# A change to a kernel

A Trainium2 kernel in raw Bass. Each change is traced through the code before it is run; then its result is given, and at the end why.

## The inputs

From the reference program:

~~~python
D_MODEL = 2048
BATCH = 1
SEQ = 128
DEPTH = 1
DEC_BATCH = 1
DEC_SEQ = 512
PAST_LEN = 256
GRID_W = 64
N_HEADS = 16
N_KV_HEADS = 4
HEAD_DIM = 128
Q_GROUP = N_HEADS // N_KV_HEADS
ATTN_WIDTH = N_HEADS * HEAD_DIM
KV_WIDTH = N_KV_HEADS * HEAD_DIM
WINDOW = 128
BLOCK = 128
CONV_WIDTH = D_MODEL // 2
CONV_KERNEL = 31
N_EXPERTS = 16
D_EXPERT = D_MODEL // 2
EC_FACTOR = 2
ROPE_BASE = 10000.0
EPS = 1e-6
N_MOD = 6
NEG = -1e30
SPLITS = (2 * CONV_WIDTH,
          2 * CONV_WIDTH + ATTN_WIDTH,
          2 * CONV_WIDTH + ATTN_WIDTH + KV_WIDTH,
          2 * CONV_WIDTH + ATTN_WIDTH + 2 * KV_WIDTH,
          2 * CONV_WIDTH + ATTN_WIDTH + 2 * KV_WIDTH + D_MODEL)
IN_COLS = 2 * CONV_WIDTH + ATTN_WIDTH + 2 * KV_WIDTH + 2 * D_MODEL
kernel_name = "hybrid_diffusion_conformer_swa_ec_step"
_drawn_inputs = setup_inputs
def setup_inputs(seed: int = 0) -> dict:
    key = jax.random.key(seed)
    ks = jax.random.split(key, 32)
    f32 = jnp.float32
    nrm = lambda k, shp, s: jax.random.normal(k, shp, f32) * s
    D = D_MODEL
    return {
        "x_prompt": nrm(ks[0], (BATCH, SEQ, D), 1.0),
        "x_sample": nrm(ks[1], (DEC_BATCH, DEC_SEQ, D), 1.0),
        "c": nrm(ks[2], (DEC_BATCH, D), 1.0),
        "cache_k": nrm(ks[3], (DEC_BATCH, DEPTH, PAST_LEN, N_KV_HEADS, HEAD_DIM), 1.0),
        "cache_v": nrm(ks[4], (DEC_BATCH, DEPTH, PAST_LEN, N_KV_HEADS, HEAD_DIM), 1.0),
        "c_ctx": nrm(ks[5], (D,), 1.0),
        "w_ada": nrm(ks[6], (DEPTH, D, N_MOD * D), 0.5 * D ** -0.5),
        "b_ada": nrm(ks[7], (DEPTH, N_MOD * D), 0.01),
        "norm1_g": 1.0 + nrm(ks[8], (DEPTH, D), 0.01),
        "w_in": nrm(ks[9], (DEPTH, D, IN_COLS), D ** -0.5),
        "conv_dw": nrm(ks[10], (DEPTH, CONV_KERNEL, CONV_WIDTH), CONV_KERNEL ** -0.5),
        "conv_dw_b": nrm(ks[11], (DEPTH, CONV_WIDTH), 0.01),
        "conv_ln_g": 1.0 + nrm(ks[12], (DEPTH, CONV_WIDTH), 0.01),
        "conv_ln_b": nrm(ks[13], (DEPTH, CONV_WIDTH), 0.01),
        "w_conv_out": nrm(ks[14], (DEPTH, CONV_WIDTH, D), CONV_WIDTH ** -0.5),
        "attn_sink": nrm(ks[15], (DEPTH, N_HEADS), 0.5),
        "w_attn_out": nrm(ks[16], (DEPTH, ATTN_WIDTH, D), ATTN_WIDTH ** -0.5),
        "w_out": nrm(ks[17], (DEPTH, D, D), D ** -0.5),
        "norm2_g": 1.0 + nrm(ks[18], (DEPTH, D), 0.01),
        "w_router": nrm(ks[19], (DEPTH, D, N_EXPERTS), D ** -0.5),
        "b_router": nrm(ks[20], (DEPTH, N_EXPERTS), 0.01),
        "w_exp_gate": nrm(ks[21], (DEPTH, N_EXPERTS, D, D_EXPERT), D ** -0.5),
        "w_exp_up": nrm(ks[22], (DEPTH, N_EXPERTS, D, D_EXPERT), D ** -0.5),
        "w_exp_down": nrm(ks[23], (DEPTH, N_EXPERTS, D_EXPERT, D), D_EXPERT ** -0.5),
        "final_norm_g": 1.0 + nrm(ks[24], (D,), 0.01),
    }
def setup_inputs(seed=0):
    import zlib
    import numpy as np
    out = dict(_drawn_inputs(seed))
    spreads = {}
    factors = {'cache_k': 6.151,
     'cache_v': 5.115,
     'b_ada': 4.327,
     'norm1_g': 5.971,
     'conv_dw_b': 8.0,
     'conv_ln_g': 8.0,
     'conv_ln_b': 8.0,
     'attn_sink': 8.0,
     'norm2_g': 8.0,
     'b_router': 8.0,
     'final_norm_g': 5.661}
    for name, (base, spread) in spreads.items():
        noise = np.random.default_rng([zlib.crc32(name.encode()), seed]).standard_normal(out[name].shape)
        drawn = base * np.exp(spread * noise) if base else spread * noise
        out[name] = __import__('jax').numpy.asarray(drawn.astype(out[name].dtype))
    for name, factor in factors.items():
        out[name] = (out[name] * factor).astype(out[name].dtype)
    return out
~~~

## The kernel

This version passes the check below. Parts that the changes do not touch are left out, as marked.

~~~python
import concourse.bass as bass
from concourse import mybir
from concourse.alu_op_type import AluOpType as ALU
F32 = mybir.dt.float32
F32R = mybir.dt.float32r
U32 = mybir.dt.uint32
ACT = mybir.ActivationFunctionType
AX = mybir.AxisListType.X
ds = bass.ds
D = 2048
KT = D // 128
NL = 512
NC = 128
N = NL + NC
PAST = 256
NH, NKV, HD = 16, 4, 128
GROUP = NH // NKV
CW = D // 2
CT = CW // 128
TAPS = 31
PAD = TAPS // 2
NE = 16
FT = (D // 2) // 128
CAPL, CAPC = 2 * NL // NE, 2 * NC // NE
CAP = CAPL + CAPC
# ... lines 26 to 28 left out
HALF = N // 2
ZW = PAD + NL + 2 * PAD + NC + PAD
CO = ZW - 2 * PAD
UNIT = 2048
RAW, SPL = 4, 2
A1, QN, GN, SN, TN, CN, ON = 2 * KT, 24, 16, 32, 16, 8, 16
# ... lines 35 to 40 left out
KH = KT // 2
PAIRS = (QN + GN - NKV) // 2
PLAIN = NKV // 2
FAST = PAIRS - PLAIN
FIRST = 4 * PLAIN
MM_ALL = FIRST + 7 * FAST
# ... lines 47 to 49 left out
G_O = G_C + CN
G_E = G_O + ON
CREDIT = SPL
CONDW = 62
SLOTS = CAP
PIECES = 2 * KT + 2 * FT
EU = PIECES // 2
ERING = 12
# ... lines 58 to 66 left out
    at = first + stride * k
    return at % RAW, at // RAW + i * (body * stride // RAW)
def build(nc, a, out):
    def sem(name):
        return nc.alloc_semaphore(name)
    base = 16512
    X0 = base
    R0 = X0 + 2 * KT * N * 4
    S0 = R0 + RAW * UNIT * 4
    Y0 = S0 + 2 * SPL * UNIT * 4
    Z0 = 229344
    names = {}
    def at(name, shape, dtype, offset):
        offset = (offset + 31) // 32 * 32
        names[name] = nc.alloc_sbuf_tensor_at(name, shape, dtype, offset=offset)
        size = 4
        for x in shape[1:]:
            size *= x
        assert offset + size <= Z0, (name, offset + size)
        return names[name], offset + size
# ... lines 87 to 122 left out
    nrm, _ = at("nrm", [128, 4, 8], F32, o - 2 * N * 4)
# ... lines 124 to 126 left out
    att8, _ = at("att8", [128, 8, N], F32, o)
# ... lines 128 to 156 left out
    t3s, _ = at("t3s", [128, KH, HALF], F32, R0)
    t3lo, o = at("t3lo", [128, KH, HALF], F32R, R0)
    t1hi, o = at("t1hi", [128, KH, HALF], F32R, o)
    t1s, _ = at("t1s", [128, KH, HALF], F32, o)
    t1lo, o = at("t1lo", [128, KH, HALF], F32R, o)
    t2hi, o = at("t2hi", [128, KH, HALF], F32R, o)
    t2s, _ = at("t2s", [128, KH, HALF], F32, o)
# ... lines 164 to 166 left out
    hls, _ = at("hls", [128, KT, N], F32, X0 + KT * N * 4)
    assert o <= Z0
    alo, o = at("alo", [128, CT, N], F32R, Y0)
    ahi, o = at("ahi", [128, CT, N], F32R, Y0 + CT * ZW * 4)
# ... lines 171 to 175 left out
    ls1, _ = at("ls1", [128, 672], F32, Y0 + CT * ZW * 4)
    ls2, _ = at("ls2", [128, 672], F32, Y0 + CT * ZW * 4 + 2688)
    ls3, _ = at("ls3", [128, 672], F32, Y0 + CT * ZW * 4 + 2 * 2688)
    lq, _ = at("lq", [128, 2, 672], F32, Y0 + CT * ZW * 4 + 3 * 2688)
    ON0 = Y0 + 2 * CT * N * 4 + (CT * ZW - CT * N) * 4
    gscrow, o = at("gscrow", [128, 2, D], F32, Y0)
# ... lines 182 to 186 left out
    cprod, _ = at("cprod", [128, 2, NE, KT], F32, o - N * 4)
# ... lines 188 to 190 left out
    shslot, o = at("shslot", [SLOTS, D], F32, ON0)
    g2slot, o = at("g2slot", [SLOTS, D], F32, o)
# ... lines 193 to 200 left out
    lgt, o = at("lgt", [128, 256], F32, Y0)
    lg5, o = at("lg5", [128, 5, NE], F32, o)
    sm5b, o = at("sm5b", [128, 5], F32, o)
    rs16, o = at("rs16", [128, 5, 16], F32, o)
    work, o = at("work", [16, N], F32, o)
# ... lines 206 to 211 stand in the diff
    ysl, o = at("ysl", [SLOTS, D], F32, o)
    hid, o = at("hid", [SLOTS, 512], F32, o)
# ... lines 214 to 219 stand in the diff
    ering, o = at("ering", [128, ERING, UNIT], F32, X0)
    assert o == R0 + 2 * UNIT * 4
    ehi, o = at("ehi", [128, AHEAD, UNIT], F32R, o)
# ... lines 223 to 229 stand in the diff
    ps = nc.alloc_psum_tensor("ps", [128, 2, 512], F32)
    pt = nc.alloc_psum_tensor("pt", [128, 2, 512], F32)
    def dr(name, shape):
        return nc.dram_tensor(name, shape, F32).ap()
# ... lines 234 to 236 left out
    zr_d = dr("glu_rows", [CT, 128, N])
# ... lines 238 to 241 left out
    acc_d = dr("tokens_acc", [N, D])
    z_d = dr("tokens_z", [N, ROW])
    raw_loaded = [sem(f"raw_loaded{i}") for i in range(RAW)]
    raw_freed = [sem(f"raw_freed{i}") for i in range(RAW)]
# ... lines 246 to 251 left out
    slot_loaded = [sem(f"slot_loaded{i}") for i in range(ERING)]
# ... lines 253 to 274 left out
    attn_loaded, attn_hi, attn_lo = (*q_loaded, kv_loaded, values_loaded), sem("attn_hi"), sem("attn_lo")
# ... lines 276 to 278 left out
    ln_act, ln_hi, ln_lo = sem("ln_act"), sem("ln_hi"), sem("ln_lo")
    ml_loaded = [sem("ml_loaded0"), sem("ml_loaded1")]
    mix_sum, mix_hi, mix_lo = sem("mix_sum"), sem("mix_hi"), sem("mix_lo")
# ... lines 282 to 285 left out
    rt_loaded, wrg_made, cst_sum, cst_mm = sem("rt_loaded"), sem("wrg_made"), sem("cst_sum"), sem("cst_mm")
    post_tr, post_mm, x_turned, z_turned = sem("post_tr"), sem("post_mm"), sem("x_turned"), sem("z_turned")
    acc_stored, z_stored = [sem("acc_stored0"), sem("acc_stored1")], [sem("z_stored0"), sem("z_stored1")]
    sq_mm, rstd_stored = sem("sq_mm"), sem("rstd_stored")
    lgt_made = sem("lgt_made")
    rt_pe, rt_vec, rt_act = sem("rt_pe"), sem("rt_vec"), sem("rt_act")
    ex_hi, ex_lo, ex_mm = sem("ex_hi"), sem("ex_lo"), sem("ex_mm")
    xe_loaded, xe_made = sem("xe_loaded"), sem("xe_made")
# ... lines 294 to 300 stand in the diff
    kept, zrow_stored, zt_loaded = sem("kept"), [sem("zrow_stored0"), sem("zrow_stored1")], sem("zt_loaded")
    blk_loaded, b12_loaded = slot_loaded[4:8], kept
    fin_tr, fin_act, fin_vec, fin_c = st_mm, sp_hi, sp_lo, combined
    fin_scaled, fin_sq, fin_root = s_made, e1_made, t_hi
    fin_stored = sem("fin_stored")
    passed = sem("passed")
    SEGS = [(0, 0, 0, HALF), (HALF, 1, 0, NL - HALF), (NL, 1, NL - HALF, HALF)]
    def used_slot(n):
        return 16 if n < 4 else 16 * PAIRS if n < 8 else 0
    def att_steps():
        return [(h, j) for h in range(GROUP) for j in range(NL // 128 + 1)]
    STEPS = att_steps()
    NS = len(STEPS)
    CUT = [min(3 * k, NS) for k in range(US + 1)]
    ON_MM = CREDIT + QN + GN + SN + TN + 2 * CN
    ROLE = (0, 0, None, 2, 1, 3, 0)
# ... lines 317 to 322 left out
    def half(form, hi):
# ... lines 324 to 327 left out
    def made(form, k):
        if form[0] == "B":
            return half(form, False)[:, k, :].bitcast(F32)
        return {"T1": t1s, "T2": t2s, "T3": t3s, "T4": hls[:, 0:KH, HALF:N]}[form][:, k, :]
    def banks(v):
        return (pu[:, 3, 0:HALF], ps[:, 0, 0:HALF], ps[:, 1, 0:HALF]) if v % 2 else tuple(
            pu[:, c, 0:HALF] for c in range(3))
# ... lines 335 to 337 left out
    def sync_program(sp):
        def load(src, slot, use, first=False):
            if not first:
                sp.wait_ge(raw_freed[slot], 2 * use)
            sp.dma_start(raw[:, slot, :], src).then_inc(raw_loaded[slot], 16)
        sp.dma_start(cond[:, :, :], a["cond"]).then_inc(cond_loaded, 16)
        for c in range(4):
            sp.dma_start(xin[:, 4 * c:4 * c + 4, :], a["x"][:, 4 * c:4 * c + 4, :]).then_inc(slot_loaded[c], 16)
        for d in range(2):
            sp.dma_start(wfirst[:, d, :], a["w_in"][d]).then_inc(first_loaded[d], 16)
        for j in range(A1):
            load(a["w_ada"][ada_of(j)], *ada_use(j), first=j < RAW)
        for d in (2, 3):
            load(a["w_in"][d], *raw_use(G_Q, 1, U, 0, d))
        def load_block(u, b, at_):
            d, h = NKV + 2 * u + b // 2, b % 2
            sp.dma_start(blk[at_], a["w_in"][d][:, KH * 128 * h:KH * 128 * h + KH * 128]).then_inc(blk_loaded[at_], 16)
        sp.wait_ge(h_lo, KT)
        for u in range(PLAIN + 1):
            for n, b in enumerate((0, 2, 1, 3)):
                if u:
                    sp.wait_ge(sp_lo, 4 * (u - 1) + n + 1)
                load_block(u, b, b)
        for v in range(1, FAST):
            sp.wait_ge(sp_lo, product(v - 1, 3) + 1)
            load_block(PLAIN + v, 0, place(v, 0))
            sp.wait_ge(sp_lo, product(v - 1, 4) + 1)
            sp.wait_ge(s_made, 4 * v)
            load_block(PLAIN + v, 2, place(v, 2))
            sp.wait_ge(sp_lo, product(v - 1, 5) + 1)
            load_block(PLAIN + v, 3, 3)
            sp.wait_ge(sp_lo, product(v - 1, 6) + 1)
            load_block(PLAIN + v, 1, place(v, 1))
        sp.wait_ge(st_mm, product(FAST - 1, 2) + 1)
        for i in range(SN // US):
            for k in range(US):
                slot, use = raw_use(G_S, 3, US, i, k)
                load(a["w_in"][i * US + (QN + GN + k)], slot, use)
                for b in range(2):
                    at_ = G_S + 3 * k + 1 + b
                    if i == 0 and k == 0 and b == 1:
                        sp.wait_ge(st_mm, product(FAST - 1, 3) + 1)
                    load(a["w_ada"][i * (2 * US) + (A1 + 2 * k + b)], at_ % RAW, at_ // RAW + i * (3 * US // RAW))
        for name, first, n in (("w_attn_out", G_T, TN), ("w_conv_out", G_C, CN), ("w_out", G_O, ON)):
            with sp.Fori(0, n // U) as i:
                for k in range(U):
                    load(a[name][i * U + k], *raw_use(first, 1, U, i, k))
        def expert_unit(e, j):
            sp.dma_start(ering[:, (j + LEAD) % ERING, :],
                         a["w_experts"][e * EU + j]).then_inc(slot_loaded[(j + LEAD) % ERING], 16)
        for j in range(EU):
            if j < ERING - LEAD:
                sp.wait_ge(raw_freed[j], 2 * ((G_E + RAW - 1 - j) // RAW))
            if j == ERING - LEAD:
                sp.wait_ge(dense_mm, ON_MM + ON)
            if j == ERING:
                sp.wait_ge(xe_loaded, 16)
            if j >= ERING:
                sp.wait_ge(ex_lo, j - ERING + 1)
            expert_unit(0, j)
        with sp.Fori(1, NE) as e:
            for j in range(EU):
# ... lines 400 to 417 stand in the diff
        pool.memset(ident[:, :], 0.0).then_inc(const_made, 1)
        pool.memset(ones[:, :], 1.0 / D).then_inc(const_made, 1)
        pool.memset(condw[:, :, :], 0.0).then_inc(const_made, 1)
# ... lines 421 to 449 left out
        for n, src in enumerate((hhi, hlo)):
# ... lines 451 to 490 left out
        for m in range(CT):
            if m == CT - 1:
                pool.wait_ge(st_mm, product(FAST - 1, 4) + 1)
                pool.wait_ge(sp_lo, product(FAST - 1, 5) + 1)
                pool.wait_ge(s_made, 4 * FAST)
                load_keys(0)
                load_values(0)
                pool.wait_ge(st_mm, product(FAST - 1, 5) + 1)
# ... lines 499 to 505 left out
        for b in range(2):
            pool.wait_ge(zrow_stored[b], 16 * (CT // 2))
# ... lines 508 to 516 left out
        for m in range(KT // 2):
            if m >= 4:
                pool.wait_ge(attn_lo, 2 * (m - 3))
# ... lines 520 to 523 left out
        pool.wait_ge(attn_lo, KT)
# ... lines 525 to 545 left out
        pool.dma_start(wr[:, :, :], a["w_router"]).then_inc(rt_loaded, 16)
# ... lines 547 to 549 left out
        pool.wait_ge(mix_lo, KT)
        pool.dma_start(brow[:, :], a["b_router"].rearrange("e o -> (e o)").partition_broadcast(128)).then_inc(rt_loaded, 16)
        for dst, first in ((shslot, 0), (g2slot, 64)):
            for s, p0, p1 in ((0, 0, CAPL), (1, CAPL, SLOTS)):
# ... lines 554 to 556 left out
        for t in range(ON):
            cols = slice(128 * t, 128 * t + 128)
            if t + 3 < ON:
# ... lines 560 to 563 left out
            pool.dma_start(acc_d[:, cols].rearrange(tok, p=128), xst[:, t % 2, :, :]).then_inc(acc_stored[t % 2], 16)
            pool.wait_ge(z_turned, t + 1)
            pool.dma_start(z_d[:, cols].rearrange(tok, p=128), zst[:, t % 2, :, :]).then_inc(z_stored[t % 2], 16)
        pool.wait_ge(rt_vec, RV_RSTD)
        pool.dma_start(z_d[:, D:ROW].rearrange(tok, p=128), rs16[:, :, :]).then_inc(rstd_stored, 16)
        def gather(e):
            pool.indirect_dma_start(xe[:, :], None, z_d[:, :],
                                    bass.IndirectOffsetOnAxis(ap=idx_all[:, e:e + 1], axis=0)).then_inc(xe_loaded, 16)
        def scatter(e):
            pool.indirect_dma_start(acc_d[:, :], bass.IndirectOffsetOnAxis(ap=idx_all[:, e:e + 1], axis=0), ysl[:, :],
                                    None, compute_op=ALU.add).then_inc(y_added, 16)
        for b in range(2):
            pool.wait_ge(z_stored[b], 16 * (ON // 2))
            pool.wait_ge(acc_stored[b], 16 * (ON // 2))
# ... lines 578 to 583 stand in the diff
                gather(e + 1)
            if e:
                pool.wait_ge(y_added, 16 * e)
            pool.sem_inc(y_free, 1)
# ... lines 588 to 601 stand in the diff
    RV_TOP = RV_AFF + 3 * (CAPL // 8) - 1 + 3 * (CAPC // 8) - 1 + 2
    RV_END = RV_TOP + 2
    def tensor_program(pe):
        def ada_unit(slot, use, u, bank, read=None):
            pe.wait_ge(raw_loaded[slot], 16 * (use + 1))
# ... lines 607 to 618 left out
        def dense(d, p, dk, pk, hi, lo, k0, k1, off, kts):
            for kt in range(k0, k1):
                w = off + kt * 128
                for c in range(2):
                    o = pu[:, 2 * pk + c, 0:HALF]
                    cols = slice(c * HALF, c * HALF + HALF)
                    nc.tensor.matmul(o, whi[:, dk, w:w + 128], hi[:, kt, cols], start=kt == 0, stop=False)
                    nc.tensor.matmul(o, whi[:, dk, w:w + 128], lo[:, kt, cols], start=False, stop=False)
                    last = nc.tensor.matmul(o, wlo[:, dk, w:w + 128], hi[:, kt, cols], start=False,
# ... lines 628 to 788 left out
        def opening(c, k0, k1):
            for at_ in range(k0, k1):
# ... lines 791 to 793 left out
                w, cols, o = slice(128 * kt, 128 * kt + 128), slice(c * HALF, c * HALF + HALF), pu[:, c, 0:HALF]
# ... lines 795 to 799 left out
        for i in range(SN // US):
            for k in range(US):
# ... lines 802 to 810 left out
                if i == 0 and k == 0:
                    opening(0, 0, KH)
                    pe.wait_ge(combined, 5 * FAST)
# ... lines 814 to 845 left out
        for t in range(TN):
            d = D_T + t
            dense_start(d, d)
            for kt in range(KT):
                if t == 0:
                    pe.wait_ge(attn_hi, kt + 1)
                    pe.wait_ge(attn_lo, kt + 1)
# ... lines 853 to 863 left out
        pe.wait_ge(ln_hi, CT)
        pe.wait_ge(ln_lo, CT)
# ... lines 866 to 871 left out
        pe.wait_ge(mix_lo, KT)
        def post(t):
# ... lines 874 to 880 left out
            last.then_inc(post_tr, 1)
# ... lines 882 to 899 left out
        pe.wait_ge(res_sum, ON)
# ... lines 901 to 906 left out
        last = nc.tensor.matmul(pu[:, 0, 128:160], lgt[:, 128:256], ident[:, 0:32], start=False, stop=True,
                                skip_group_check=True)
        last.then_inc(rt_pe, 1)
        pe.wait_ge(x_turned, ON)
        pe.wait_ge(z_turned, ON)
# ... lines 912 to 917 left out
        nc.tensor.transpose(pt[0:SLOTS, 0, NE:2 * NE], idxf[:, :], ident[0:16, 0:16]).then_inc(rt_pe, 1)
        def slots_turn(g, made, turn, bank):
            pe.wait_ge(xe_made, made)
            pe.wait_ge(psu_lo, turn + 1)
            for k in range(4):
                c = 128 * (4 * g + k)
                last = nc.tensor.transpose(ps[:, bank, SLOTS * k:SLOTS * k + SLOTS], xe[:, c:c + 128],
                                           ident[0:SLOTS, 0:SLOTS])
            last.then_inc(psu_mm, 1)
        def hid_turn(made, turn, bank):
            pe.wait_ge(hid_done, made)
            pe.wait_ge(psu_lo, turn + 1)
            for k in range(4):
                last = nc.tensor.transpose(ps[:, bank, SLOTS * k:SLOTS * k + SLOTS], hid[:, 128 * k:128 * k + 128],
                                           ident[0:SLOTS, 0:SLOTS])
            last.then_inc(psu_mm, 1)
        def expert(e, following):
            for j in range(EU):
                if j in (0, 8):
                    pe.wait_ge(y_made, 2 * e + (j // 8 + 1))
# ... lines 938 to 944 left out
                for b in range(2):
                    k = 2 * (j % 8 if h < 2 else j % 4) + b
                    hi, lo = (xhi[:, k, :], xlo[:, k, :]) if h < 2 else (hthi[:, k, :], htlo[:, k, :])
                    for left, ring in ((hi, ehi), (hi, elo), (lo, ehi)):
                        for c in range(2):
                            w = 1024 * b + 512 * c
                            last = nc.tensor.matmul(pu[0:SLOTS, 2 * (h % 2) + c, :], left, ring[:, j % AHEAD, w:w + 512],
# ... lines 952 to 958 left out
                if following and 18 <= j < 22:
                    slots_turn(j - 18, 4 * e + (j - 18 + 5), TURNS * e + (j - 12), j % 2)
        for g in range(4):
            slots_turn(g, g + 1, g, g % 2)
# ... lines 963 to 970 stand in the diff
                for k in range(4):
                    c = 128 * (4 * h + k)
                    last = nc.tensor.transpose(pu[:, h, 128 * k:128 * k + 128], fin[:, q, c:c + 128], ident[:, :])
                last.then_inc(fin_tr, 1)
    def scalar_program(act):
        def split_hi(slot, use, d, dk):
            act.wait_ge(raw_loaded[slot], 16 * (use + 1))
# ... lines 978 to 989 left out
        for kt in range(KT):
            act.wait_ge(slot_loaded[kt // 4], 16)
            if kt >= 2:
                act.wait_ge(sq_summed, kt - 1)
            nc.scalar.activation((t2 if kt % 2 else t3)[:, :], xin[:, kt, :], ACT.Square).then_inc(sq_made, 1)
# ... lines 995 to 1020 left out
        def v_out(d):
# ... lines 1022 to 1025 left out
            nc.scalar.copy(vst[:, :].rearrange("p (c n) -> p c n", c=2),
                           pu[:, 2 * (d % 2):2 * (d % 2) + 2, 0:HALF]).then_inc(v_read, 1)
# ... lines 1028 to 1047 left out
        def form_hi(form, k):
            act.wait_ge(t_made, KH * FORMS.index(form) + k + 1)
            nc.scalar.copy(half(form, True)[:, k, :], made(form, k)).then_inc(t_hi, 1)
# ... lines 1051 to 1126 left out
        act.wait_ge(st_mm, product(FAST - 1, 1) + 1)
        split_hi(*raw_use(G_S, 3, US, 0, 0), QN + GN, 0)
        sigmoid(CT - 1)
        def softmax(i, n):
# ... lines 1131 to 1135 left out
            if j < 4:
                nc.scalar.activation(pe_[:, 0:w], sm[:, 0:w], ACT.Exp, bias=nm[:, 0:1], scale=SCALE,
                                     accum_out=dn[:, 0:1])
                nc.scalar.activation(dn[:, 1:2], sinks[:, head], ACT.Exp, bias=nm[:, 0:1])
                nc.scalar.activation(pe_[:, w:w + PAST], ps[:, 1, 0:PAST], ACT.Exp, bias=nm[:, 0:1], scale=SCALE,
                                     accum_out=dn[:, 2:3]).then_inc(att_exp, 1)
            else:
                nc.scalar.activation(pe_[:, 0:NC], ps[:, 0, 0:NC], ACT.Exp, bias=nm[:, 0:1], scale=SCALE,
                                     accum_out=dn[:, 0:1])
# ... lines 1145 to 1160 left out
        def stage_s(i):
# ... lines 1162 to 1164 left out
            for k in range(US):
# ... lines 1166 to 1170 left out
                for x in range(parts):
# ... lines 1172 to 1181 left out
                    if x == parts - 1:
# ... lines 1183 to 1186 left out
                        nc.scalar.activation(th[:, k % 2, :].rearrange("p (c n) -> p c n", c=2),
                                             pu[:, 2 * (k % 2):2 * (k % 2) + 2, 0:HALF], ACT.Tanh,
                                             scale=0.5).then_inc(th_ready, 1)
# ... lines 1190 to 1202 left out
        def ln_squares():
            for m in range(CT):
# ... lines 1205 to 1207 left out
                nc.scalar.activation(lq[:, m % 2, 0:CO], zt[:, m, 0:CO], ACT.Square).then_inc(ln_sq, 1)
# ... lines 1209 to 1211 left out
        def ln_swish():
            act.wait_ge(ln_c, LN_RSTD)
            for m in range(CT):
                act.wait_ge(ln_c, LN_RSTD + m + 1)
                if m >= 2:
                    act.wait_ge(ln_lo, m - 1)
                row = lt2 if m % 2 else lt1
                for c0, z0, w in ((0, 0, NL), (NL, NL + 2 * PAD, NC)):
                    last = nc.scalar.activation(row[:, c0:c0 + w], zt[:, m, z0:z0 + w], ACT.Silu,
                                                scale=convp[:, 1, m:m + 1], bias=convp[:, 2, m:m + 1])
                last.then_inc(ln_act, 1)
                act.wait_ge(ln_act, m + 1)
                if m == 0:
                    act.wait_ge(ln_c, LN_RSTD + CT)
# ... lines 1226 to 1247 left out
        def tokens_out(t):
            act.wait_ge(post_tr, t + 1)
# ... lines 1250 to 1252 left out
        for t in range(ON):
# ... lines 1254 to 1258 left out
            nc.scalar.activation(sq[:, :], xres[:, t % 3, :], ACT.Square).then_inc(res_sq, 1)
            finish_split(t, D_T + TN + CN, G_O, None, ON)
        tokens_out(ON - 1)
        act.wait_ge(post_mm, ON)
# ... lines 1263 to 1270 left out
        def unit_hi(e, j):
            slot = (j + LEAD) % ERING
            act.wait_ge(slot_loaded[slot], 32 * e + (16 * (j // ERING + 1) + used_slot(slot)))
            nc.scalar.copy(ehi[:, j % AHEAD, :], ering[:, slot, :]).then_inc(ex_hi, 1)
        def turned_hi(dst, turn, bank):
            act.wait_ge(psu_mm, turn + 1)
            nc.scalar.copy(dst, ps[:, bank, 0:4 * SLOTS].rearrange("p (k s) -> p k s", k=4)).then_inc(psu_hi, 1)
        def silu(e, h):
            act.wait_ge(ex_mm, e * EU + 8 * (h + 1))
            nc.scalar.activation(hid[:, :], pu[0:SLOTS, 2 * h, :], ACT.Silu).then_inc(hid_silu, 1)
        act.wait_ge(dense_mm, ON_MM + ON)
# ... lines 1282 to 1285 left out
        def expert(e, following):
            for j in range(EU):
# ... lines 1288 to 1291 left out
                if following or j + AHEAD < EU:
# ... lines 1293 to 1296 left out
                if following and 18 <= j < 22:
                    g = j - 18
                    turned_hi(xhi[:, 4 * g:4 * g + 4, :], TURNS * e + (6 + g), g % 2)
        def tile_root(g):
            act.wait_ge(fin_c, 5 * FAST + 7 * g + 3)
            q0, q1 = FIN[g]
            nc.scalar.activation(fst[:, 2, q0:q1], fst[:, 4, q0:q1], ACT.Sqrt).then_inc(fin_root, 1)
        with act.Fori(0, NE - 1) as e:
# ... lines 1305 to 1325 stand in the diff
        D_C = QN + GN + SN + TN
        if isinstance(d, int):
            prev = d - SPL
            if prev < D_C:
# ... lines 1330 to 1334 left out
    LN_R = 1 + CT + 2
    LN_RSTD = LN_R + 4
    ln_sum2 = sem("ln_sum2")
    def vector_program(vec):
# ... lines 1339 to 1358 left out
        def add_bias(turned, rows, bank, n):
            vec.wait_ge(ada_turned, turned)
            nc.vector.tensor_tensor(mod[:, rows, :], bank[:, 128:128 + 2 * n].rearrange("p (a c) -> p a c", c=2),
                                    bada[:, rows].unsqueeze(2).to_broadcast([128, n, 2]), ALU.add).then_inc(mod_ready, 1)
# ... lines 1363 to 1380 left out
        nc.vector.tensor_tensor(t2[:, :].rearrange("p (q n) -> p q n", q=5), ident[:, :].unsqueeze(1).to_broadcast(t5),
                                root.unsqueeze(2).to_broadcast(t5), ALU.mult).then_inc(norm_t, 1)
# ... lines 1383 to 1547 left out
        for v in range(FAST):
# ... lines 1549 to 1595 left out
            else:
                vec.wait_ge(glu_z, CT - 1)
# ... lines 1598 to 1601 left out
        vec.wait_ge(st_mm, product(FAST - 1, 3) + 1)
# ... lines 1603 to 1605 left out
        vec.wait_ge(glu_z, CT)
        vec.sem_inc(psum_free[1], SKIP // 2)
        ztf = zt[:, :, :].rearrange("p m c -> p (m c)")
        def maxima(i, n):
# ... lines 1610 to 1615 left out
            if j < 4:
# ... lines 1617 to 1620 left out
                nc.vector.tensor_tensor_reduce(out=sm[:, 0:w], in0=ps[:, 0, 0:w], in1=mask[:, m0:m0 + w], scale=1.0,
                                               scalar=mx[:, 0:1], op0=ALU.add, op1=ALU.max,
                                               accum_out=mx[:, 1:2]).then_inc(att_v, 1)
# ... lines 1624 to 1659 left out
        def conv_rows():
            for b in range(2):
                vec.wait_ge(zrow_stored[b], 16 * (CT // 2))
# ... lines 1663 to 1708 left out
        for m in range(KT):
            vec.wait_ge(attn_hi, m + 1)
            nc.vector.tensor_tensor(hlo[:, m, :], att8[:, m % 8, :], hhi[:, m, :].bitcast(F32),
                                    ALU.subtract).then_inc(attn_lo, 1)
# ... lines 1713 to 1727 left out
        def ln_mean():
            vec.wait_ge(conv_done, TAPS * CT + 1)
# ... lines 1730 to 1760 left out
        def ln_low():
            for m in range(CT):
                vec.wait_ge(ln_hi, m + 1)
                row = lt2 if m % 2 else lt1
                nc.vector.tensor_tensor(alo[:, m, :], row[:, 0:N], ahi[:, m, :].bitcast(F32),
                                        ALU.subtract).then_inc(ln_lo, 1)
        vec.wait_ge(attn_lo, KT)
# ... lines 1768 to 1787 left out
        for m in range(KT):
# ... lines 1789 to 1802 left out
            nc.vector.tensor_tensor(hlo[:, m, :], row, hhi[:, m, :].bitcast(F32), ALU.subtract).then_inc(mix_lo, 1)
# ... lines 1804 to 1810 left out
        def tokens_z(t):
# ... lines 1812 to 1816 left out
            cols = slice(128 * t, 128 * t + 128)
# ... lines 1818 to 1821 left out
        for t in range(ON):
# ... lines 1823 to 1837 left out
            if t == 0:
                vec.wait_ge(rt_loaded, 32)
# ... lines 1840 to 1861 left out
        vec.wait_ge(post_mm, ON)
# ... lines 1863 to 1866 left out
        tokens_z(ON - 1)
# ... lines 1868 to 1882 left out
        rt(nc.vector.tensor_copy(rs16[:, :, :], root.unsqueeze(2).to_broadcast(b5)))
        assert rv[0] == RV_RSTD
        vec.wait_ge(rt_pe, 1)
        rt(nc.vector.tensor_tensor(lg5[:, :, :], pu[:, 0, 0:160].rearrange("p (t e) -> p t e", e=32)[:, :, 0:NE],
                                   root.unsqueeze(2).to_broadcast(b5), ALU.mult))
        rt(nc.vector.tensor_tensor(lg5[:, :, :], lg5[:, :, :], cst[:, :, :], ALU.add))
        rt(nc.vector.tensor_reduce(sm5b[:, :], lg5[:, :, :], AX, ALU.max))
        rt(nc.vector.tensor_tensor(lg5[:, :, :], lg5[:, :, :], sm5b[:, :].unsqueeze(2).to_broadcast(b5), ALU.subtract))
# ... lines 1891 to 1894 left out
        rt(nc.vector.tensor_tensor(lg5[:, :, :], lg5[:, :, :], sm5b[:, :].unsqueeze(2).to_broadcast(b5), ALU.mult))
        assert rv[0] == RV_AFF
        vec.wait_ge(rt_pe, 2)
        for src, w0, w1, s0, cap in ((ps[0:16, 0, :], 0, NL, 0, CAPL), (ps[0:16, 1, 0:NC], NL, N, CAPL, CAPC)):
            for r in range(cap // 8):
                s8 = slice(s0 + 8 * r, s0 + 8 * r + 8)
# ... lines 1901 to 1906 left out
        rt(nc.vector.tensor_scalar(idxf[:, CAPL:SLOTS], idxu[:, CAPL:SLOTS], float(NL), None, ALU.add))
        assert rv[0] == RV_TOP, (rv, RV_TOP)
        vec.wait_ge(rt_pe, 3)
        rt(nc.vector.tensor_copy(gate_all[:, :], pt[0:SLOTS, 0, 0:NE]))
        rt(nc.vector.tensor_copy(idx_all[:, :], pt[0:SLOTS, 0, NE:2 * NE]))
# ... lines 1912 to 1917 stand in the diff
            nc.vector.tensor_tensor(elo[:, j % AHEAD, :], ering[:, slot, :], ehi[:, j % AHEAD, :].bitcast(F32),
                                    ALU.subtract).then_inc(ex_lo, 1)
        def turned_lo(dst, hi, turn, bank):
            vec.wait_ge(psu_hi, turn + 1)
            nc.vector.tensor_tensor(dst, ps[:, bank, 0:4 * SLOTS].rearrange("p (k s) -> p k s", k=4), hi.bitcast(F32),
                                    ALU.subtract).then_inc(psu_lo, 1)
        def modulate(e, g):
            vec.wait_ge(xe_loaded, 16 * (e + 1) if isinstance(e, int) else e * 16 + 16)
            cols = slice(512 * g, 512 * g + 512)
            nc.vector.scalar_tensor_tensor(out=xe[:, cols], in0=xe[:, cols], scalar=xe[:, D:D + 1], in1=shslot[:, cols],
                                           op0=ALU.mult, op1=ALU.add).then_inc(xe_made, 1)
        def gated(e, h):
            vec.wait_ge(hid_silu, 2 * e + (h + 1))
            gate = gate_all[:, e:e + 1] if isinstance(e, int) else gate_all[:, ds(e, 1)]
            nc.vector.scalar_tensor_tensor(out=hid[:, :], in0=pu[0:SLOTS, 2 * h + 1, :], scalar=gate, in1=hid[:, :],
                                           op0=ALU.mult, op1=ALU.mult).then_inc(hid_done, 1)
        def slots_y(e, h):
# ... lines 1935 to 1937 left out
            cols = slice(1024 * h, 1024 * h + 1024)
            nc.vector.tensor_tensor(ysl[:, cols].rearrange(c2, c=2), pu[0:SLOTS, 2 * h:2 * h + 2, :],
                                    g2slot[:, cols].rearrange(c2, c=2), ALU.mult).then_inc(y_made, 1)
# ... lines 1941 to 1948 left out
        def expert(e, following):
            for j in range(EU):
# ... lines 1951 to 1954 left out
                if following or j + AHEAD < EU:
                    unit_lo(e, j + AHEAD)
                if j == 10:
                    turned_lo(htlo[:, 0:4, :], hthi[:, 0:4, :], TURNS * e + 4, 0)
                if following and 11 <= j < 15:
                    modulate(e + 1, j - 11)
# ... lines 1961 to 1966 stand in the diff
            expert(e, True)
        expert(NE - 1, False)
        fc = [0]
        def fc_link(ins):
            fc[0] += 1
            ins.then_inc(fin_c, 1)
            vec.wait_ge(fin_c, 5 * FAST + fc[0])
# ... lines 1974 to 1980 stand in the diff
            vec.wait_ge(fin_root, 4 * KH + g + 1)
            fc_link(nc.vector.tensor_tensor(inv, root, root, ALU.mult))
            fc_link(nc.vector.tensor_tensor(inv, inv, ms, ALU.mult))
            fc_link(nc.vector.tensor_scalar(inv, inv, -0.5, 1.5, ALU.mult, ALU.add))
            fc_link(nc.vector.tensor_tensor(root, root, inv, ALU.mult))
# ... lines 1986 to 2000 stand in the diff
    with nc.Block() as block:
        @block.sync
        def _(sp):
            sync_program(sp)
        @block.gpsimd
        def _(pool):
            pool_program(pool)
        @block.tensor
        def _(pe):
            tensor_program(pe)
        @block.scalar
        def _(act):
            scalar_program(act)
        @block.vector
        def _(vec):
            vector_program(vec)
def laid_out(x):
# ... lines 2018 to 2027 left out
    tok = np.concatenate([w["x_sample"][0], w["x_prompt"][0]], axis=0)
    o = {}
    o["x"] = f(tok.reshape(N, KT, 128).transpose(2, 1, 0))
    o["cond"] = f(np.stack([per_channel(w["c"][0]), per_channel(w["c_ctx"])], axis=2))
    o["w_ada"] = blocks(w["w_ada"][0])
    o["b_ada"] = per_channel(w["b_ada"][0])
    o["norms"] = f(np.stack([np.repeat(per_channel(g)[:, :, None], 2, axis=2)
                             for g in (w["norm1_g"][0], w["norm2_g"][0], w["final_norm_g"])], axis=1))
    win = blocks(w["w_in"][0])
    glu = 2 * CT
    q0, k0, v0, ga0 = glu, glu + NH, glu + NH + NKV, glu + NH + 2 * NKV
    order = [*range(v0, v0 + NKV), *range(k0, k0 + NKV), *range(q0, q0 + NH)]
    for m in range(CT):
        order += [CT + m, m]
    order += list(range(ga0, ga0 + 2 * KT))
    o["w_in"] = f(win[order])
    o["taps"] = f(w["conv_dw"][0].T.reshape(CT, 128, TAPS).transpose(1, 0, 2))
    o["convp"] = f(np.stack([per_channel(w[n][0]) for n in ("conv_dw_b", "conv_ln_g", "conv_ln_b")], axis=1))
# ... lines 2046 to 2105 left out
~~~

## The check

Each version is built for the chip and then run in the instruction-level simulator with its race detector on. The run must end, and the outputs must be finite and agree with the reference within bounds. A version can fail by a data race, a semaphore race, a deadlock, NaN or inf, wrong values, a read of memory that it has not written, or a refusal by the build. The simulator fills memory that was never written with NaN and refuses most reads of bytes that still belong to an earlier tile.

## Change 1, to the kernel above

~~~diff
--- before.py
+++ after.py
@@ -206,6 +206,10 @@
     vals, o = at("vals", [16, SLOTS], F32, o)
     idxu, o = at("idxu", [16, SLOTS], U32, o)
     idxf, o = at("idxf", [16, SLOTS], F32, o)
+    steps64, _ = at("steps64", [128, 64], F32, Y0)
+    hot_at, _ = at("hot_at", [SLOTS, 10], F32, Y0 + 256)
+    hot_id, _ = at("hot_id", [SLOTS, 1], F32, Y0 + 256 + 64)
+    hot, _ = at("hot", [SLOTS, N], F32, o - 2 * SLOTS * 4 - SLOTS * 4 - N * 4)
     gate_all, o = at("gate_all", [SLOTS, NE], F32, o)
     idx_all, o = at("idx_all", [SLOTS, NE], U32, o)
     xe, o = at("xe", [SLOTS, ROW], F32, o)
@@ -214,6 +218,7 @@
     xhi, o = at("xhi", [128, KT, SLOTS], F32R, o)
     xlo, o = at("xlo", [128, KT, SLOTS], F32R, o)
     fsq, _ = at("fsq", [128, 2, 1024], F32, o - 2 * KT * SLOTS * 4)
+    fsv, _ = at("fsv", [128, 2, 1024], F32, X0 + 10 * UNIT * 4)
     hthi, o = at("hthi", [128, FT, SLOTS], F32R, o)
     htlo, o = at("htlo", [128, FT, SLOTS], F32R, o)
     assert o <= ON0, (o, ON0)
@@ -223,7 +228,7 @@
     elo, o = at("elo", [128, AHEAD, UNIT], F32R, o)
     assert o <= Y0, (o, Y0)
     fin, o = at("fin", [128, 5, D], F32, X0)
-    fout, o = at("fout", [128, 5, KT, 128], F32, o)
+    fout, o = at("fout", [128, KT, N], F32, o)
     fst, o = at("fst", [128, 5, 8], F32, o)
     assert o <= R0 + 2 * UNIT * 4
     pu = nc.alloc_psum_tensor("pu", [128, 4, 512], F32)
@@ -294,7 +299,8 @@
     psu_mm, psu_hi, psu_lo = sem("psu_mm"), sem("psu_hi"), sem("psu_lo")
     hid_silu, hid_done = sem("hid_silu"), sem("hid_done")
     y_made, y_free, y_added = sem("y_made"), sem("y_free"), sem("y_added")
-    y_last = [sem("y_last0"), sem("y_last1")]
+    y_last, fin_scaledp = sem("y_last"), sem("fin_scaledp")
+    hot_made, last_mm, last_sum, fin_sqv = attn_lo, post_tr, mix_lo, ln_lo
     st_mm, sp_hi, sp_lo = sem("st_mm"), sem("sp_hi"), sem("sp_lo")
     s_made, e1_made, combined = sem("s_made"), sem("e1_made"), sem("combined")
     t_made, t_hi, t_lo = sem("t_made"), sem("t_hi"), sem("t_lo")
@@ -400,18 +406,22 @@
                 sp.wait_ge(ex_lo, e * EU + (j - ERING + 1))
                 expert_unit(e, j)
         sp.wait_ge(ex_lo, NE * EU - 5)
-        for h in range(2):
-            sp.wait_ge(y_last[h], 16)
+        for h in (1, 0):
+            if h:
+                sp.wait_ge(y_added, 16 * (NE - 1))
+            else:
+                sp.wait_ge(y_last, 16)
             cols = slice(1024 * h, 1024 * h + 1024)
             for q in range(5):
                 sp.dma_start(fin[:, q, cols], acc_d[128 * q:128 * q + 128, cols]).then_inc(slot_loaded[5 * h + q], 16)
-        for q in range(5):
+        for q0, q1 in ((0, 1), (1, 3), (3, 5)):
             for h in range(2):
-                sp.wait_ge(fin_vec, MM_ALL + 2 * q + h + 1)
-                sp.wait_ge(fin_act, MM_ALL + 2 * q + h + 1)
-                sp.dma_start(out["y"][8 * h:8 * h + 8, :, 128 * q:128 * q + 128].rearrange("k p n -> p k n"),
-                             fout[:, q, 8 * h:8 * h + 8, :]).then_inc(fin_stored, 16)
-        sp.wait_ge(fin_stored, 16 * 10)
+                sp.wait_ge(fin_vec, MM_ALL + 2 * (q1 - 1) + h + 1)
+                sp.wait_ge(fin_act, MM_ALL + 2 * (q1 - 1) + h + 1)
+                toks = slice(128 * q0, 128 * q1)
+                sp.dma_start(out["y"][8 * h:8 * h + 8, :, toks].rearrange("k p n -> p k n"),
+                             fout[:, 8 * h:8 * h + 8, toks]).then_inc(fin_stored, 16)
+        sp.wait_ge(fin_stored, 16 * 6)
     def pool_program(pool):
         def settle():
             pool.sem_inc(passed, 1)
@@ -578,6 +588,7 @@
         pool.wait_ge(rstd_stored, 16)
         pool.wait_ge(rt_vec, RV_END)
         gather(0)
+        pool.dma_start(steps64[:, :], a["iota"]).then_inc(rt_loaded, 16)
         for e in range(NE):
             if e + 1 < NE:
                 pool.wait_ge(psu_mm, 4 + TURNS * e)
@@ -588,14 +599,17 @@
             if e + 1 < NE:
                 pool.wait_ge(y_made, 2 * e + 4)
                 scatter(e)
-        for h in range(2):
-            pool.wait_ge(y_made, 2 * NE + 1 + h)
-            pool.indirect_dma_start(acc_d[:, :], bass.IndirectOffsetOnAxis(ap=idx_all[:, NE - 1:NE], axis=0),
-                                    ysl[:, 1024 * h:1024 * h + 1024], None, element_offset=1024 * h,
-                                    compute_op=ALU.add).then_inc(y_last[h], 16)
+        pool.wait_ge(y_made, 2 * NE + 1)
+        pool.indirect_dma_start(acc_d[:, :], bass.IndirectOffsetOnAxis(ap=idx_all[:, NE - 1:NE], axis=0),
+                                ysl[:, 0:1024], None, element_offset=0, compute_op=ALU.add).then_inc(y_last, 16)
+        pool.wait_ge(fin_c, 5 * FAST + 14)
+        for q in (2, 4):
+            nc.gpsimd.tensor_scalar(fin[:, q, :], fin[:, q, :], fst[:, 2, q:q + 1], None,
+                                    ALU.mult).then_inc(fin_scaledp, 1)
         pool.wait_ge(vx_stored, 16 * NKV)
         pool.wait_ge(rope_stored, 16 * (2 * NKV + NH))
     FIN = ((0, 1), (1, 5))
+    SQ_ACT = ((1, 0), (1, 1), (0, 0), (1, 2), (0, 1), (1, 3), (0, 2), (1, 4))
     RV_RSTD = 7
     RV_LOGITS = 11
     RV_AFF = 14
@@ -963,8 +977,21 @@
         with pe.Fori(0, NE - 1) as e:
             expert(e, True)
         expert(NE - 1, False)
+        pe.wait_ge(hot_made, KT + 4)
+        pe.wait_ge(y_made, 2 * NE + 2)
         for q in range(5):
-            pe.wait_ge(fin_scaled, 4 * FAST + q + 1)
+            if q >= 2:
+                pe.wait_ge(last_sum, KT + q - 1)
+            for c in range(2):
+                last = nc.tensor.matmul(pu[:, 2 * (q % 2) + c, :], hot[:, 128 * q:128 * q + 128],
+                                        ysl[:, 1024 + 512 * c:1536 + 512 * c], start=True, stop=True)
+            last.then_inc(last_mm, 1)
+        pe.wait_ge(last_sum, KT + 5)
+        for q in range(5):
+            if q in (2, 4):
+                pe.wait_ge(fin_scaledp, q // 2)
+            else:
+                pe.wait_ge(fin_scaled, 4 * FAST + (q + 3) // 2)
             for h in range(4):
                 if q:
                     pe.wait_ge(fin_vec if h % 2 else fin_act, MM_ALL + 2 * (q - 1) + h // 2 + 1)
@@ -1305,21 +1332,23 @@
             expert(e, True)
         expert(NE - 1, False)
         nc.scalar.activation(fst[:, 4, 7:8], ones[:, 0:1], ACT.Sqrt)
-        for h in range(2):
-            for q in range(5):
-                act.wait_ge(slot_loaded[5 * h + q], 32 * NE + 16 + used_slot(5 * h + q))
-                if 5 * h + q >= 2:
-                    act.wait_ge(fin_sq, FAST + 5 * h + q - 1)
-                nc.scalar.activation(fsq[:, (5 * h + q) % 2, :], fin[:, q, 1024 * h:1024 * h + 1024], ACT.Square,
-                                     accum_out=fst[:, h, q:q + 1]).then_inc(fin_sq, 1)
-                if h == 1 and q == 2:
-                    tile_root(0)
+        for n, (h, q) in enumerate(SQ_ACT):
+            if h:
+                act.wait_ge(last_sum, KT + q + 1)
+            else:
+                act.wait_ge(slot_loaded[q], 32 * NE + 16 + used_slot(q))
+            if n >= 2:
+                act.wait_ge(fin_sq, FAST + n - 1)
+            nc.scalar.activation(fsq[:, n % 2, :], fin[:, q, 1024 * h:1024 * h + 1024], ACT.Square,
+                                 accum_out=fst[:, h, q:q + 1]).then_inc(fin_sq, 1)
+            if n == 5:
+                tile_root(0)
         tile_root(1)
         for q in range(5):
             for h in (0, 2):
                 act.wait_ge(fin_tr, MM_ALL + 4 * q + h + 1)
                 for k in range(4):
-                    last = nc.scalar.activation(fout[:, q, 4 * h + k, :], pu[:, h, 128 * k:128 * k + 128], ACT.Identity,
+                    last = nc.scalar.activation(fout[:, 4 * h + k, 128 * q:128 * q + 128], pu[:, h, 128 * k:128 * k + 128], ACT.Identity,
                                                 scale=norms[:, 2, 4 * h + k, 0:1])
                 last.then_inc(fin_act, 1)
     def d_done(d):
@@ -1912,6 +1941,18 @@
         assert rv[0] == RV_END, (rv, RV_END)
         vec.sem_inc(psu_lo, 2)
         vec.sem_inc(y_made, 2)
+        def one_hot():
+            vec.wait_ge(rt_loaded, 48)
+            nc.vector.tensor_copy(hot_id[:, :], idx_all[:, NE - 1:NE]).then_inc(hot_made, 1)
+            nc.vector.tensor_scalar(hot_at[:, :], steps64[0:SLOTS, 0:10], -64.0, 65.0, ALU.mult,
+                                    ALU.add).then_inc(hot_made, 1)
+            vec.wait_ge(hot_made, KT + 2)
+            nc.vector.tensor_scalar(hot_at[:, :], hot_at[:, :], hot_id[:, :], None, ALU.add).then_inc(hot_made, 1)
+            vec.wait_ge(hot_made, KT + 3)
+            nc.vector.tensor_tensor(hot[:, :].rearrange("p (c n) -> p c n", c=10),
+                                    steps64[0:SLOTS, :].unsqueeze(1).to_broadcast([SLOTS, 10, 64]),
+                                    hot_at[:, :].unsqueeze(2).to_broadcast([SLOTS, 10, 64]),
+                                    ALU.is_equal).then_inc(hot_made, 1)
         def unit_lo(e, j):
             vec.wait_ge(ex_hi, e * EU + (j + 1))
             slot = (j + LEAD) % ERING
@@ -1961,6 +2002,8 @@
                 if following and 18 <= j < 22:
                     g = j - 18
                     turned_lo(xlo[:, 4 * g:4 * g + 4, :], xhi[:, 4 * g:4 * g + 4, :], TURNS * e + (6 + g), g % 2)
+                if not following and j == 12:
+                    one_hot()
                 if j in (19, 23):
                     slots_y(e, (j - 19) // 4)
         with vec.Fori(0, NE - 1) as e:
@@ -1974,7 +2017,9 @@
         def tile_rstd(g):
             q0, q1 = FIN[g]
             s0, s1, root, ms, inv = (fst[:, n, q0:q1] for n in range(5))
-            vec.wait_ge(fin_sq, FAST + 5 + q1)
+            vec.wait_ge(fin_sq, FAST + (8 if g else 3))
+            if g:
+                vec.wait_ge(fin_sqv, CT + 2)
             fc_link(nc.vector.tensor_tensor(ms, s0, s1, ALU.add))
             fc_link(nc.vector.tensor_scalar(ms, ms, 1.0 / D, EPS, ALU.mult, ALU.add))
             fc_link(nc.vector.reciprocal(inv, ms))
@@ -1986,15 +2031,31 @@
         def channels_out(q):
             for h in (1, 3):
                 vec.wait_ge(fin_tr, MM_ALL + 4 * q + h + 1)
-                nc.vector.tensor_tensor(fout[:, q, 4 * h:4 * h + 4, :],
+                nc.vector.tensor_tensor(fout[:, 4 * h:4 * h + 4, 128 * q:128 * q + 128],
                                         pu[:, h, :].rearrange("p (k n) -> p k n", k=4),
                                         norms[:, 2, 4 * h:4 * h + 4, 0:1].to_broadcast([128, 4, 128]),
                                         ALU.mult).then_inc(fin_vec, 1)
+        def last_added(q):
+            vec.wait_ge(last_mm, ON + q + 1)
+            vec.wait_ge(slot_loaded[5 + q], 32 * NE + 16 + used_slot(5 + q))
+            half = fin[:, q, 1024:2048].rearrange("p (c n) -> p c n", c=2)
+            nc.vector.tensor_tensor(half, half, pu[:, 2 * (q % 2):2 * (q % 2) + 2, :], ALU.add).then_inc(last_sum, 1)
+        def squares(q):
+            vec.wait_ge(slot_loaded[q], 32 * NE + 16 + used_slot(q))
+            nc.vector.tensor_tensor_reduce(out=fsv[:, q - 3, :], in0=fin[:, q, 0:1024], in1=fin[:, q, 0:1024], scale=1.0,
+                                           scalar=0.0, op0=ALU.mult, op1=ALU.add,
+                                           accum_out=fst[:, 0, q:q + 1]).then_inc(fin_sqv, 1)
         for q in range(5):
-            if q < 2:
+            last_added(q)
+        tile_rstd(0)
+        for q in (3, 4):
+            squares(q)
+        for q in range(5):
+            if q == 1:
                 tile_rstd(q)
-            nc.vector.tensor_scalar(fin[:, q, :], fin[:, q, :], fst[:, 2, q:q + 1], None,
-                                    ALU.mult).then_inc(fin_scaled, 1)
+            if q not in (2, 4):
+                nc.vector.tensor_scalar(fin[:, q, :], fin[:, q, :], fst[:, 2, q:q + 1], None,
+                                        ALU.mult).then_inc(fin_scaled, 1)
             if q:
                 channels_out(q - 1)
         channels_out(4)
~~~

### Trace

1. The diff, hunk by hunk.
 - Allocation: `steps64`, `hot_at`, `hot_id` at Y0 (over `lgt`), and `hot` over `work`.
 - `fsv` [128,2,1024] at `X0 + 10 * UNIT * 4`.
 - `fout` becomes [128,KT,N].
 - Semaphores: `y_last` becomes single, `fin_scaledp` is new, and `hot_made`, `last_mm`, `last_sum`, `fin_sqv` alias `attn_lo`, `post_tr`, `mix_lo`, `ln_lo`.
 - Sync: `fin` loads run h=1 then h=0, followed by 6 output DMAs.
 - Pool: an iota load, one half-width scatter, scaling of tiles 2 and 4.
 - PE: ten one-hot matmuls into `pu`, and new waits before the transposes.
 - ScalarE: squares ordered by `SQ_ACT`, and the new `fout` index.
 - VectorE: `one_hot`, `last_added`, `squares`, changed `tile_rstd` waits, scaling of tiles 0, 1, 3.

2. `hot` and its helpers. The bases are X0=16512, R0=98432, S0=131200 and Y0=163968. `steps64` takes 256 bytes at Y0, `hot_at` takes 40 bytes at Y0+256, and `hot_id` takes 4 at Y0+320. All lie inside the 1024 bytes of `lgt`. `hot` starts at o - 960 - 2560, which is the start of `work`, and is 2560 bytes long. Is `lgt` still being read when iota lands? The DMA follows `pool.wait_ge(rt_vec, RV_END)`, which comes after `vec.wait_ge(rt_pe, 3)`, and PE reads `lgt` before its first `rt_pe` increment. That closes it.

3. One-hot arithmetic. `hot_at` = -64·s[c] + 65 + id. With s[n]=n+1 this is id - 64c + 1, equal to n+1 exactly when n = id - 64c. That is right for a 1-based iota; the iota array itself is in left-out lines. The printed `rt_loaded` increments give 32, and the third gives 48, which `one_hot` waits for. `attn_lo` stands at KT=16. The first two instructions bring it to 18 (`KT + 2`), the add to 19 (`KT + 3`), the compare to 20, and PE waits `KT + 4`. Each dependent read has its wait.

4. One-hot matmuls. `y_made` starts at 2 and gains 2 per expert, so after the last it is 34 = 2·NE+2, the value PE waits for. By then `slots_y` has read all four `pu` banks. q=0 uses banks 0,1, q=1 uses 2,3, and q=2 reuses 0,1 after `last_sum` KT+1, which is q=0's addition. q=4 waits KT+3, q=2's addition. Each 512-column fp32 output is one bank with `start=True`. The operands are both F32 on 80 partitions. Transposes wait KT+5. No bank is shared without an order.

5. `fin` loads and last sums. Sync reads columns 1024:2048 after `y_added` 240, so experts 0 to 14 are in. The last scatter touches only columns 0:1024 of `acc_d`, which are disjoint. `last_added(q)` waits for the load of `slot_loaded[5 + q]` and for the matmul (`ON + q + 1`). The in-place addition has identical input and output patterns with a PSUM second operand, so it is legal. The h=0 loads follow `y_last` 16.

6. Tail counts. `fin_scaled` is counted for q=0,1,3 as 1,2,3, and PE waits (q+3)//2 = 1,2,3. Pool's two increments are waited as q//2 = 1,2. Pool waits `fin_c` 5·FAST+14, the two `tile_rstd` calls at 7 links each (three before the root, four after). Output waits for q1=1,3,5 are MM_ALL+h+1, +4+h+1 and +8+h+1, six DMAs, and the last wait is 16·6. The counts close.

7. Space under the tail. `fin` is 5·2048·4 = 40960 bytes from X0. `fout` is 16·640·4 = 40960 bytes after it, ending at X0+81920 = 98432. `fst` is therefore at 98432, with 160 bytes (5 rows of 8 floats). Where is `fsv`? X0 + 10·2048·4 = X0+81920 = 98432. This is the same address. `fsv[:, 0, 0:40]` is exactly `fst`.

8. Does any order make this overlay harmless? `squares(3)` writes `out=fsv[:, q - 3, :]`, that is `fsv[:, 0, :]`, over all of `fst`. In VectorE order it follows `tile_rstd(0)`, which waits `fin_root` from `tile_root(0)`, issued by ScalarE after n=5. ScalarE then runs n=6, (0,2), and n=7, (1,4), with `accum_out=fst[:, h, q:q + 1]`, writing `fst[:,0,2]` and `fst[:,1,4]`. Their waits are `slot_loaded[2]` and `last_sum` KT+5 plus `fin_sq` FAST+5 and FAST+6, all raised without `squares(3)`. ScalarE does not wait for `fin_sqv` here. In the other direction, `squares(3)` waits only for `slot_loaded[3]`; VectorE takes `fin_sq` FAST+8 later, in `tile_rstd(1)`. So two engines write the same bytes with no order between them.

9. More of the same overlay. Within VectorE, `squares(3)` writes float 16, which is `fst[:,2,0]`, the reciprocal root just computed for tile 0. The next reader of it is `tensor_scalar(fin[:, 0, :], ..., fst[:, 2, 0:1])`, with only `squares(4)` between and no wait on the write. The instruction also writes its own accumulator `fst[:,0,3]` inside its `out`. The Trainium skill's VectorE page says the pipeline DRAIN does not make a same-engine read-after-write safe, though it also says one intervening VectorE instruction removed the measured staleness.

10. Values if the race were ignored. `fst[:,1,1]`, `fst[:,1,2]`, `fst[:,1,3]` and `fst[:,0,1]` hold sums from n≤5 and are replaced by squares of single elements of tile 3. `tile_rstd(1)` then adds those, so ms for tiles 1 to 3 is far too small. Tile 0 is scaled by a squared element instead of 1/rms. On a chip the results would be finite but plainly wrong, so no timing rescues the version.

11. Remaining places. `fsq` (8192 bytes) lies over 10240 bytes of `xhi`/`xlo` as before. The double buffer `fsq[:, n % 2]` is guarded by `fin_sq` FAST+n-1. Pool's scaling of tiles 2 and 4 follows `fin_c` +14, after `fin_sq` FAST+8 and `fin_sqv` CT+2, so every square of those tiles has read them. GpSimd touches only SBUF there. No earlier fault appears.

12. Weighing. The aliases, the one-hot sum and the wait counts hold on the printed lines. The fault is the `fsv` base equal to the `fst` base. It is met first as unordered writes by VectorE (`fsv[:, 0, :]`) and ScalarE (`fst[:,0,2]`, `fst[:,1,4]`), which a race detector should report before the output comparison. On a chip wrong values would follow. The forecast is a data race.

Verdict before the run: it fails with a data race (chance of passing: 3 in 100).

### Result

The version failed with a semaphore race.

~~~text
SemaphoreRace: SP (I-1005) increments semaphore 122:slot_loaded5 from 800 to 816 and is not ordered after Activation (I-19555)'s wait for it >= 800, which can be met by SP (I-968) (incremented it to 800) and also by this update: on hardware the wait may pass after either.
~~~

## Trying a fix

SP's I-1005 is the h=1, q=0 `fin` load, which raises `slot_loaded[5]` from 800 to 816. Activation's wait is `unit_hi` for expert 15's second use of slot 5: 480 + 32 + `used_slot` 288 = 800. The left-out LEAD is likely 10, making that unit 19. `sp.wait_ge(ex_lo, NE * EU - 5)` covers only units 0 to 18, enough for slots 0 to 4. Running h=1 first removed the `y_last` waits ahead of slots 5 to 9. `y_added` 240 concerns earlier experts only. SP must know that all five remaining waits passed; `ex_lo` at `NE * EU` covers slots 5 to 9 at once. Steps 7 to 10 also hold a separate fault: `fsv` overlies `fst`. Ring slot 11 gives it free bytes.

~~~diff
--- before.py
+++ after.py
@@ -219,5 +219,5 @@
     xlo, o = at("xlo", [128, KT, SLOTS], F32R, o)
     fsq, _ = at("fsq", [128, 2, 1024], F32, o - 2 * KT * SLOTS * 4)
-    fsv, _ = at("fsv", [128, 2, 1024], F32, X0 + 10 * UNIT * 4)
+    fsv, _ = at("fsv", [128, 2, 1024], F32, X0 + 11 * UNIT * 4)
     hthi, o = at("hthi", [128, FT, SLOTS], F32R, o)
     htlo, o = at("htlo", [128, FT, SLOTS], F32R, o)
@@ -406,5 +406,5 @@
                 sp.wait_ge(ex_lo, e * EU + (j - ERING + 1))
                 expert_unit(e, j)
-        sp.wait_ge(ex_lo, NE * EU - 5)
+        sp.wait_ge(ex_lo, NE * EU)
         for h in (1, 0):
             if h:
~~~

The last `ex_lo` increment follows every `unit_hi` wait through `ex_hi`, and no weight unit needs a `fin` load, so the new count orders all ten loads without a cycle. `fsv` then takes 8192 bytes from 106624 to 114816, beyond `fst` and ending where `ehi` starts; its ring slot was last used at unit 13. Remaining risks are the reused semaphores and the iota base, which rest partly on left-out lines. A pass is likely. Chance of passing: 84 in 100.

The patched version passed the check.

The run confirms that both edits together pass; the patched version was not run on a chip, and neither edit was tested alone. `NE * EU` cures the fault. It holds all five h=1 loads until VectorE has split units 19 to 23, more than the first four of them need: slot 5 + q asks only for `ex_lo` at `NE * EU - 4 + q`, so a wait inside the loop would also serve. The try's sentence that SP must know that all five waits passed is too strict: each load could instead be ordered after the landing of the weight load that its semaphore's wait counts. LEAD as 10 was a guess at a left-out line.

## Why change 1 failed

The deciding rule, for DMA loads on one semaphore and a `>=` wait: an increment that the wait does not count must be ordered after that wait, or after the increments that it counts. Before the change, `y_last[1]` gave this order, since it followed `y_made` 34 and so expert 15's last unit. The Trainium skill's DMA page adds that two DMAs in flight on one semaphore can satisfy a wait before the first has landed, so a chip could split stale weights (not run).

The trace in hindsight. Step 5 went wrong. It read "`last_added(q)` waits for the load of `slot_loaded[5 + q]`" as an ordering of data and never asked who else still waited on those semaphores. Recounting `ex_lo` at 379 against 384 units, five short, would have shown five slots with open waits.

Step 11's "No earlier fault appears" is false for the same reason, and so is step 12's claim that the wait counts hold. Step 12 ranked the `fsv` overlay first. Steps 7 and 8 are right that it sits on `fst`. It was a real second fault, but one met later, since `squares` needs the h=0 loads, which follow `y_last`. The patched version does not have it: `X0 + 11 * UNIT * 4` = 106624 is past `fst`'s end at 98592.

Step 10 overstates: tile 3 likely keeps its own `accum_out` sum, so it would lose only one half, and tile 2 depends on which engine writes `fst[:,0,2]` last.

To carry over. When a change moves DMA loads earlier or swaps their order while they reuse ring semaphores, list every earlier wait on each semaphore and show that the new load is ordered after that wait, or after the increments that the wait counts. Freed bytes do not show that the semaphore's last wait is done.
